# A change to a kernel

A Trainium2 kernel in Tile for eight cores. Each change is traced through the code before it is run; then its result is given, and at the end why.

## The inputs

From the reference program:

~~~python
D_MODEL = 1024
BATCH = 1
SEQ = 1024
DEPTH = 1
DSW_GROUPS = ((128, 1), (512, 4), (2048, 16))
N_DSW_GROUPS = 3
DSW_HEADS_PER_GROUP = 4
DSW_HEAD_DIM = 64
DSW_BLOCK = 128
DSW_QKV_WIDTH = N_DSW_GROUPS * DSW_HEADS_PER_GROUP * DSW_HEAD_DIM
DSW_OUT_WIDTH = DSW_HEADS_PER_GROUP * DSW_HEAD_DIM
ROPE_THETA = 10000.0
GDN_HEADS = 8
GDN_HEAD_DIM = 128
GDN_WIDTH = GDN_HEADS * GDN_HEAD_DIM
GDN_CONV = 4
GDN_CHUNK = 64
D_FF = 2816
EPS = 1e-6
IN_WIDTHS = (DSW_QKV_WIDTH, DSW_QKV_WIDTH, DSW_QKV_WIDTH,
             3 * GDN_WIDTH,
             GDN_HEADS, GDN_HEADS,
             GDN_WIDTH,
             D_MODEL, D_MODEL)
D_IN = sum(IN_WIDTHS)
kernel_name = "hybrid_dilated_swa_gated_deltanet_macaron"
_drawn_inputs = setup_float32
def setup_float32(seed: int = 0) -> dict:
    key = jax.random.key(0)
    ks = jax.random.split(key, 20)
    f32 = jnp.float32
    def nrm(k, shape, fan_in):
        return jax.random.normal(k, shape, f32) * (fan_in ** -0.5)
    def gain(k, shape):
        return 1.0 + 0.01 * jax.random.normal(k, shape, f32)
    dt = jnp.exp(jax.random.uniform(ks[9], (DEPTH, GDN_HEADS), f32, np.log(1e-3), np.log(1e-1)))
    return {
        "x": jax.random.normal(ks[0], (BATCH, SEQ, D_MODEL), f32),
        "ffn1_norm": gain(ks[1], (DEPTH, D_MODEL)),
        "ffn1_w_gate": nrm(ks[2], (DEPTH, D_MODEL, D_FF), D_MODEL),
        "ffn1_w_up": nrm(ks[3], (DEPTH, D_MODEL, D_FF), D_MODEL),
        "ffn1_w_down": nrm(ks[4], (DEPTH, D_FF, D_MODEL), D_FF),
        "mix_norm": gain(ks[5], (DEPTH, D_MODEL)),
        "w_in": nrm(ks[6], (DEPTH, D_MODEL, D_IN), D_MODEL),
        "gdn_conv_w": nrm(ks[7], (DEPTH, GDN_CONV, 3 * GDN_WIDTH), GDN_CONV),
        "gdn_a_log": jnp.log(jax.random.uniform(ks[8], (DEPTH, GDN_HEADS), f32, 1.0, 16.0)),
        "gdn_dt_bias": dt + jnp.log(-jnp.expm1(-dt)),
        "gdn_out_norm": gain(ks[10], (DEPTH, GDN_HEAD_DIM)),
        "w_branch_a": nrm(ks[11], (DEPTH, DSW_OUT_WIDTH, D_MODEL), DSW_OUT_WIDTH),
        "w_branch_b": nrm(ks[12], (DEPTH, GDN_WIDTH, D_MODEL), GDN_WIDTH),
        "w_out": nrm(ks[13], (DEPTH, D_MODEL, D_MODEL), D_MODEL),
        "ffn2_norm": gain(ks[14], (DEPTH, D_MODEL)),
        "ffn2_w_gate": nrm(ks[15], (DEPTH, D_MODEL, D_FF), D_MODEL),
        "ffn2_w_up": nrm(ks[16], (DEPTH, D_MODEL, D_FF), D_MODEL),
        "ffn2_w_down": nrm(ks[17], (DEPTH, D_FF, D_MODEL), D_FF),
        "final_norm": gain(ks[18], (D_MODEL,)),
    }
def setup_float32(seed=0):
    import zlib
    import numpy as np
    out = dict(_drawn_inputs(seed))
    spreads = {}
    factors = {'ffn1_norm': 8.0,
     'mix_norm': 8.0,
     'gdn_out_norm': 8.0,
     'ffn2_norm': 8.0,
     'final_norm': 5.804}
    for name, (base, spread) in spreads.items():
        noise = np.random.default_rng([zlib.crc32(name.encode()), seed]).standard_normal(out[name].shape)
        drawn = base * np.exp(spread * noise) if base else spread * noise
        out[name] = __import__('jax').numpy.asarray(drawn.astype(out[name].dtype))
    for name, factor in factors.items():
        out[name] = (out[name] * factor).astype(out[name].dtype)
    return out
def setup_inputs():
    return {k: jnp.asarray(v).astype(jnp.bfloat16) for k, v in setup_float32(0).items()}
~~~

## The kernel

This version passes the check below. Parts that the changes do not touch are left out, as marked.

~~~python
import numpy as np
import concourse.bass as bass
from concourse import mybir
from concourse.kernels.custom_comms import mesh
from concourse.libnrt import PhysicalAddress, get_dma_mask_from_physical, logical_to_physical_core_id
import contextlib
BF = mybir.dt.bfloat16
F32 = mybir.dt.float32
ALU = mybir.AluOpType
AF = mybir.ActivationFunctionType
AX = mybir.AxisListType
NPBF = mybir.dt.np(BF)
GROUPS = [list(range(8))]
D = 1024
EPS = 1e-6
NEG = -1.0e30
def input_shard_spec():
    return {
        "x": (None, ("core_a", "core_b"), None),
        "ffn1_w_gate": (None, None, "hbm"),
        "ffn1_w_up": (None, None, "hbm"),
        "ffn1_w_down": (None, "hbm", None),
    }
# ... lines 24 to 34 left out
    def lvl(b):
        m = (p == c).astype(np.float64)
        off = (p // (2 * b) == c // (2 * b)) & ((p // b) % 2 == 1) & ((c // b) % 2 == 0)
        return m - off
# ... lines 39 to 42 left out
def _mask_table():
    q = np.arange(128)[:, None]
    out = np.zeros((2, 128, 1280), np.float32)
    for par in range(2):
        kk = np.arange(384)[None, :]
        v0 = (2 * q + par <= kk) & (kk <= 2 * q + par + 128)
        v1 = ((q - kk) % 2 == 0) & (q <= kk) & (kk <= q + 256)
        k2 = np.arange(512)[None, :] - 384
        v2 = ((q - k2) % 8 == 0) & (k2 <= q)
        out[par] = np.where(np.concatenate([v0, v1, v2], axis=1), 0.0, NEG)
    return out.astype(NPBF)
def _rope_tables():
    half = 32
    inv = 10000.0 ** (-np.arange(half, dtype=np.float64) / half)
    t = np.arange(1024, dtype=np.float64)
    ang = inv[:, None] * t[None, :]
    cos = np.concatenate([np.cos(ang), np.cos(ang)], 0)
    sin = np.concatenate([-np.sin(ang), np.sin(ang)], 0)
    full = np.stack([cos, sin], 1).astype(np.float32)
    par = np.stack([np.concatenate([full[:, :, q::2]] * 2, 0) for q in range(2)], 0)
    return full, par.astype(np.float32)
def _peer(arm, rank):
    lg = arm.logical - arm.logical % 8 + rank
    ph = logical_to_physical_core_id(lg, arm.node_id_4, trn_type="TRN2")
    pa = PhysicalAddress.from_phys(ph, node_id=arm.node_id_4)
    legal = get_dma_mask_from_physical(arm.pa.phys, ph)
    bits = [e for e in range(16) if legal >> e & 1][:8]
    return dict(pid=pa.pnc, routing_id=pa.rid, dma_engine_mask=sum(1 << e for e in bits))
def kernel(tc, ins, outs):
    nc = tc.nc
    out = outs[0]
    PE, ACT, DVE, POOL, SP = nc.tensor, nc.scalar, nc.vector, nc.gpsimd, nc.sync
# ... lines 75 to 82 left out
    with contextlib.ExitStack() as st:
        cp = st.enter_context(tc.tile_pool(name="const", bufs=1))
        wp = st.enter_context(tc.tile_pool(name="wring", bufs=11))
        ap = st.enter_context(tc.tile_pool(name="act", bufs=1))
        sp = st.enter_context(tc.tile_pool(name="scr", bufs=2))
        pp = st.enter_context(tc.tile_pool(name="ps", bufs=4, space=bass.MemoryType.PSUM))
        def g_ps():
            return pp.tile([128, 512], F32, name="g", tag="g", bufs=4)
        def gt_ps():
            return pp.tile([128, 1024], BF, name="gt", tag="g", bufs=4)
        def s_ps():
            return pp.tile([128, 512], F32, name="s", tag="s", bufs=3)
        def tp_ps():
            return pp.tile([128, 1024], BF, name="tp", tag="tp", bufs=1)
        def tpf_ps():
            return pp.tile([128, 512], F32, name="tpf", tag="tp", bufs=1)
        def wtile(src, k, cols, q=None):
            t = wp.tile([128, 4096], BF, name="w", tag="w")
            v = t[:, : k * cols].rearrange("p (k c) -> p k c", k=k)
            (q or SP).dma_start(out=v, in_=src.rearrange("(k p) c -> p k c", p=128))
            return v
        st.enter_context(tc.manual_schedule(engines={mybir.EngineType.SP}))
        mhalf = cp.tile([128, 16], F32, name="mhalf")
        POOL.memset(mhalf[:], -0.5)
        warm = cp.tile([128, 1], F32, name="warm")
        ACT.activation(warm[:], mhalf[:, 0:1], AF.Tanh)
        xt = ap.tile([128, 2, D], BF, name="xt", tag="tB")
        for i in range(2):
            SP.dma_start(out=xt[:, i, :], in_=ins["x"][0, i * 128 : (i + 1) * 128, :])
        bt = cp.tile([128, 11, 128], BF, name="bt")
        ident = bt[:, 0, :]
        ACT.dma_start(out=ident, in_=bt_d[:, 0:128])
        gr = cp.tile([24, 128], BF, name="gr")
        for i, n in enumerate(["ffn1_norm", "mix_norm", "ffn2_norm"]):
            ACT.dma_start(out=gr[8 * i : 8 * i + 8, :], in_=ins[n][0, :].rearrange("(k p) -> k p", p=128))
        def ffn_weights(wg, wu, wd, chunks, mid=None):
            gu = []
            f0 = 0
            for n in chunks:
                gu.append((n, wtile(wg[0, :, f0 : f0 + n], 8, n), wtile(wu[0, :, f0 : f0 + n], 8, n)))
                f0 += n
                if mid and n == 256:
                    mid()
            dn = []
            for k0 in range(0, f0, 512):
                n = min(512, f0 - k0) // 128
                dn.append((n, wtile(wd[0, k0 : k0 + n * 128, :], n, D)))
            return gu, dn
# ... lines 131 to 133 left out
        ft = cp.tile([128, 3, 128], F32, name="ft")
        alog = cp.tile([128, 4], BF, name="alog")
        cw = cp.tile([128, 3, 4], BF, name="cw")
        def small_consts():
            SP.dma_start(out=bt[:, 1:, :].rearrange("p a b -> p (a b)"), in_=bt_d[:, 128:])
            SP.dma_start(out=ft[:].rearrange("p a b -> p (a b)"), in_=ft_d[:, :])
            SP.dma_start(out=alog[:, 0:1], in_=ins["gdn_a_log"][0:1, bass.ds(pid_sp, 1)].to_broadcast([128, 1]))
            SP.dma_start(out=alog[:, 1:2], in_=ins["gdn_dt_bias"][0:1, bass.ds(pid_sp, 1)].to_broadcast([128, 1]))
            with nc.allow_non_contiguous_dma(reason="small conv taps"):
                for i in range(3):
                    SP.dma_start(out=cw[:, i, :], in_=ins["gdn_conv_w"][0, :, bass.ds(pid_sp * 128 + 1024 * i, 128)].rearrange("a c -> c a"))
        w1 = ffn_weights(ins["ffn1_w_gate"], ins["ffn1_w_up"], ins["ffn1_w_down"], [128, 256, 512, 512], small_consts)
        par_pe = PE.snap(PE.partition_id() % 2)
# ... lines 147 to 150 left out
        phalf = cp.tile([128, 16], F32, name="phalf")
        POOL.memset(phalf[:], 0.5)
        ones = cp.tile([128, 8], BF, name="ones")
        POOL.memset(ones[:], 1.0)
        fence = cp.tile([1, 8], BF, name="fence")
# ... lines 156 to 159 left out
        gT = cp.tile([128, 24], F32, name="gT")
        DVE.tensor_copy(gT[:], gps[:, 0:24])
        def gain(gi, k0, nk):
            return gT[:, gi * 8 + k0 : gi * 8 + k0 + nk].unsqueeze(2).to_broadcast([128, nk, 128])
        def transpose_half(xn, h, gi, dst, act=False):
            ps = gt_ps()
            for j in range(4):
                k = h * 4 + j
                PE.transpose(ps[:, j * 128 : (j + 1) * 128], xn[:, k * 128 : (k + 1) * 128], ident)
            if act:
                for j in range(4):
                    ACT.activation(dst[:, j, :], ps[:, j * 128 : (j + 1) * 128], AF.Copy, scale=gT[:, gi * 8 + h * 4 + j : gi * 8 + h * 4 + j + 1])
            else:
                DVE.tensor_tensor(dst, ps[:, 0:512].rearrange("p (k t) -> p k t", k=4), gain(gi, h * 4, 4), ALU.mult)
        xnT = ap.tile([128, 8, 256], BF, name="xnT", tag="tA")
        xns = []
        for i in range(2):
            xn = sp.tile([128, 1028], BF, name="xn", tag="ub", bufs=3)
            ss = sp.tile([128, 2], F32, name="ss", tag="ss")
            ACT.activation(xn[:, 0:D], xt[:, i, :], AF.Square, accum_out=ss[:, 0:1])
            r = sp.tile([128, 1], F32, name="rs", tag="rs")
# ... lines 181 to 187 left out
        hid = ap.tile([128, 22 * 128], BF, name="hid", tag="tK")
        cwf = cp.tile([128, 12], F32, name="cwf")
        dg = cp.tile([128, 12, 128], BF, name="dg")
        ea = cp.tile([128, 2], F32, name="ea")
        def ffn_up(xT, ntok, gu, hidv, hook=None, rb=None):
            f = 0
            for n, g, u in gu:
                for j in range(n // 128):
                    ps = g_ps()
                    for w, o in ((g, 0), (u, 256)):
                        for k in range(8):
                            PE.matmul(ps[:, o : o + ntok], lhsT=w[:, k, j * 128 : (j + 1) * 128], rhs=xT[:, k, :], start=(k == 0), stop=(k == 7))
                    th = sp.tile([128, 256], F32, name="th", tag="th", bufs=3)
                    gate = ps[:, :ntok]
                    if rb is not None:
                        gr = sp.tile([128, 128], F32, name="gr2", tag="rt1")
                        DVE.tensor_tensor(gr[:], gate, rb[:], ALU.mult)
                        gate = gr[:]
                    ACT.activation(th[:, :ntok], gate, AF.Tanh, scale=0.5)
                    DVE.scalar_tensor_tensor(th[:, :ntok], th[:, :ntok], 1.0, gate, ALU.add, ALU.mult)
                    op = DVE.tensor_tensor(hidv[:, f, :ntok], th[:, :ntok], ps[:, 256 : 256 + ntok], ALU.mult)
                    f += 1
                    if hook:
                        hook(f, op)
        def hook1(f, op):
            if f == 9:
                DVE.tensor_copy(cwf[:], cw[:].rearrange("p a b -> p (a b)"))
                ACT.activation(ea[:, 0:1], alog[:, 0:1], AF.Exp)
                DVE.tensor_copy(ea[:, 1:2], alog[:, 1:2])
            if f in (9, 10, 11):
                for i in range(4 * (f - 9), 4 * (f - 8)):
                    DVE.tensor_scalar(dg[:, i, :], ident, cwf[:, i : i + 1], None, ALU.mult)
        hid1 = hid[:].rearrange("p (f t) -> p f t", t=256)
        ffn_up(xnT[:], 256, w1[0], hid1, hook1)
        def ffn_down(hidv, dn, nf, toks, h):
            ps = g_ps()
            f = 0
            for n, w in dn:
                for j in range(n):
                    PE.matmul(ps[:], lhsT=hidv[:, f, toks], rhs=w[:, j, h * 512 : (h + 1) * 512], start=(f == 0), stop=(f == nf - 1))
                    f += 1
            return ps
        HS = [slice(0, 512), slice(512, 1024)]
        part = ap.tile([128, D], BF, name="part", tag="tD")
        prcv = ap.tile([128, D], BF, name="prcv", tag="tE")
        x1 = ap.tile([128, D], F32, name="x1")
        ss1 = ap.tile([128, 2], F32, name="ss1")
        with tc.collective(replica_groups=GROUPS, shared_outs=[prcv[:]], sems=2, stream="pair") as cc:
            for h in range(2):
                ps = ffn_down(hid1, w1[1], 11, bass.ds(oth_pe, 128), h)
                ACT.copy(part[:, HS[h]], ps[:])
                for arm in tc.SwitchCoreId([mybir.EngineType.Pool]):
                    cc.remote_dma(prcv[:, HS[h]], part[:, HS[h]], remote_sem=cc.sems[h], **_peer(arm, arm.logical % 8 ^ 1))
                cc.wait_inc(cc.sems[h], 8, acquire=[prcv[:, HS[h]]])
        junk = sp.tile([128, 1028], BF, name="xn", tag="ub", bufs=3)
        for h in range(2):
# ... lines 244 to 248 left out
        def rstd2(ss):
            r = sp.tile([128, 1], F32, name="rs", tag="rs")
            DVE.tensor_scalar(ss[:, 0:1], ss[:, 0:1], 1.0 / D, EPS, ALU.mult, ALU.add)
            DVE.scalar_tensor_tensor(r[:], ss[:, 1:2], 1.0 / D, ss[:, 0:1], ALU.mult, ALU.add)
            POOL.tensor_tensor(r[:], r[:], mhalf[:, 0:1], ALU.pow)
            return r
        def norm_T(x, ss, gi, dst):
            r = rstd2(ss)
            xn = sp.tile([128, 1028], BF, name="xn", tag="ub", bufs=3)
            DVE.tensor_scalar(xn[:, HS[0]], x[:, HS[0]], r[:], None, ALU.mult)
            ACT.activation(xn[:, HS[1]], x[:, HS[1]], AF.Copy, scale=r[:])
            for h in range(2):
                transpose_half(xn, h, gi, dst[:, h * 4 : h * 4 + 4, :], act=(h == 1))
        wgt = [wtile(win[0, :, 6416 + 512 * i : 6416 + 512 * (i + 1)], 8, 512) for i in range(2)]
        SP.dma_start(out=fence[0:1, 0:4], in_=prcv[0:1, 0:4])
        wqkv = wp.tile([128, 8, 3, 128], BF, name="wqkv", tag="w")
        for i in (1, 0, 2):
            SP.dma_start(out=wqkv[:, :, i, :], in_=wk(pid_sp * 128 + 2304 + 1024 * i, 128))
        wgv = wp.tile([128, 8, 208], BF, name="wgv", tag="w")
        SP.dma_start(out=wgv[:, :, 192:208], in_=wk(5376, 16))
        hme = ap.tile([128, 8, 128], BF, name="hme")
        norm_T(x1, ss1, 1, hme)
        hT = ap.tile([128, 8, 8, 128], BF, name="hT", tag="big")
        mesh.tile_mesh_allgather_device(tc, hT[:], hme[:], "R p k t -> S p k R t", replica_groups=GROUPS)
        SP.dma_start(out=fence[0:1, 4:8], in_=hT[0:1, 0, 0, 0:4])
        SP.dma_start(out=wgv[:, :, 0:128], in_=wk(pid_sp * 128 + 5392, 128))
        SP.dma_start(out=wgv[:, :, 128:192], in_=wk(hd_sp * 64 + 1536, 64))
        wat = wp.tile([128, 8, 8, 64], BF, name="wat", tag="w")
        for s, o in enumerate([256, 512, 768 + 256, 768 + 512, 1536 + 256, 1536 + 512, 0, 768]):
            SP.dma_start(out=wat[:, :, s, :], in_=wk(hd_sp * 64 + o, 64))
        mk = cp.tile([128, 1280], BF, name="mk")
        SP.dma_start(out=mk[:], in_=mk_d[bass.ds(par_sp, 1), :, :].rearrange("a p c -> p (a c)"))
        rop = wp.tile([128, 4096], BF, name="rop", tag="w")
        ropf = rop[0:64, 0:2048].rearrange("p (b c) -> p b c", b=2)
        ropp = rop[:, 2048:3072].rearrange("p (b c) -> p b c", b=2)
        SP.dma_start(out=ropf, in_=rf_d[:, :, :])
        SP.dma_start(out=ropp, in_=rp_d[bass.ds(par_sp, 1), :, :, :].rearrange("a p b c -> p (a b) c"))
        gon = cp.tile([128, 128], BF, name="gon")
        SP.dma_start(out=gon[:], in_=ins["gdn_out_norm"][0:1, :].to_broadcast([128, 128]))
        gF = cp.tile([128, D], BF, name="gF")
        SP.dma_start(out=gF[:], in_=ins["final_norm"][:].unsqueeze(0).to_broadcast([128, D]))
        wgt += [wtile(win[0, :, 6416 + 512 * i : 6416 + 512 * (i + 1)], 8, 512) for i in range(2, 4)]
        wb = [wtile(ins["w_branch_b"][0, i * 512 : (i + 1) * 512, :], 4, D) for i in range(2)]
        wat_ = wp.tile([128, 4096], BF, name="w", tag="w")
        wav = wat_[0:64, :].rearrange("p (k c) -> p k c", k=4)
        SP.dma_start(out=wav, in_=ins["w_branch_a"][0, :, :].rearrange("(k p) c -> p k c", p=64))
        wo = [wtile(ins["w_out"][0, i * 512 : (i + 1) * 512, :], 4, D) for i in range(2)]
        gth = ap.tile([128, 16, 128], BF, name="gth")
        def gate_tile(i, alloc):
            ps = alloc()
            for j in range(4):
                for k in range(8):
                    PE.matmul(ps[:, j * 128 : (j + 1) * 128], lhsT=wgt[i][:, k, j * 128 : (j + 1) * 128], rhs=hme[:, k, :], start=(k == 0), stop=(k == 7))
            ACT.activation(gth[:, 4 * i : 4 * i + 4, :], ps[:].rearrange("p (a c) -> p a c", a=4), AF.Tanh, scale=0.5)
        gate_tile(0, s_ps)
        gate_tile(1, s_ps)
        def hh(k, half):
            return hT[:, k, half * 4 : half * 4 + 4, :]
        def hpar(k):
            return hT[:, k, :, bass.ds(par_pe, 64, step=2)]
        def r4(a, n=4):
            return a.rearrange("p (a c) -> p a c", a=n)
        ps = g_ps()
# ... lines 312 to 314 left out
        bd = ap.tile([128, 8, 16], F32, name="bd")
        DVE.tensor_copy(bd[:], ps[:, 0:128].rearrange("p (a c) -> p a c", a=8))
        beta = ap.tile([128, 8], F32, name="beta")
        g = ap.tile([128, 8], F32, name="g")
        xd = ap.tile([128, 8], F32, name="xd")
        ax = ap.tile([128, 8], F32, name="ax")
# ... lines 321 to 330 left out
        rg = ap.tile([128, 8, 128], F32, name="rg", tag="tC")
        DVE.tensor_tensor(rg[:], ft[:, 1, :].unsqueeze(1).to_broadcast([128, 8, 128]), g[:].unsqueeze(2).to_broadcast([128, 8, 128]), ALU.mult)
        kq = ap.tile([128, 8, 2, 128], BF, name="kq", tag="tA")
        v2 = ap.tile([128, 8, 128], BF, name="v2", tag="tE")
        dst = [kq[:, :, 1, :], kq[:, :, 0, :], v2[:]]
        ubs = {}
        def proj(i, h, alloc):
            if h == 0:
                ubs[i] = sp.tile([128, 1028], BF, name="ub", tag="ub", bufs=3)
                DVE.memset(ubs[i][:, 0:4], 0.0)
            ps = alloc()
            for k in range(8):
                PE.matmul(ps[:], lhsT=wqkv[:, k, i, :], rhs=hh(k, h), start=(k == 0), stop=(k == 7))
            ACT.copy(ubs[i][:, 4 + h * 512 : 4 + (h + 1) * 512], ps[:])
        def conv(i, h, alloc):
            ps = alloc()
            for j in range(4):
                PE.matmul(ps[:], lhsT=dg[:, i * 4 + j, :], rhs=ubs[i][:, 1 + j + h * 512 : 1 + j + (h + 1) * 512], start=(j == 0), stop=(j == 3))
            th = sp.tile([128, 512], F32, name="thc", tag="f2")
            ACT.activation(th[:], ps[:], AF.Tanh, scale=0.5)
            DVE.scalar_tensor_tensor(dst[i][:, h * 4 : h * 4 + 4, :], r4(th[:]), 1.0, r4(ps[:]), ALU.add, ALU.mult)
        proj(1, 0, g_ps)
        proj(1, 1, g_ps)
        proj(0, 0, g_ps)
        conv(1, 0, g_ps)
        conv(1, 1, g_ps)
        proj(0, 1, g_ps)
        dx = ap.tile([128, 8, 128], BF, name="dx", tag="tF")
# ... lines 359 to 363 left out
        ec = ap.tile([128, 3, 8], F32, name="ec")
        ps = g_ps()
        for i, m in enumerate([1, 0, 2]):
            PE.matmul(ps[:, i * 8 : i * 8 + 8], lhsT=ft[:, m, :], rhs=g[:], start=True, stop=True)
        ACT.activation(ec[:].rearrange("p a b -> p (a b)"), ps[:, 0:24], AF.Exp)
        conv(0, 0, g_ps)
        conv(0, 1, g_ps)
        ssq = ap.tile([128, 16], F32, name="ssq")
        sqk = sp.tile([128, 1028], BF, name="sqk", tag="ub", bufs=3)
        DVE.tensor_tensor(r4(sqk[:, 0:D], 8), kq[:, :, 0, :], kq[:, :, 0, :], ALU.mult)
        ps = g_ps()
        for ch in range(8):
            PE.matmul(ps[:, ch : ch + 1], lhsT=sqk[:, ch * 128 : (ch + 1) * 128], rhs=ones[:, 0:1], start=True, stop=True)
        DVE.tensor_scalar(ssq[:, 0:8], ps[:, 0:8], 4e-6, None, ALU.add)
        W = ap.tile([128, 8, 2, 128], BF, name="W", tag="tB")
        POOL.tensor_tensor(W[:, :, 1, :], dx[:], bt[:, 2, :].unsqueeze(1).to_broadcast([128, 8, 128]), ALU.mult)
        DVE.tensor_tensor(W[:, :, 0, :], dx[:], bt[:, 3, :].unsqueeze(1).to_broadcast([128, 8, 128]), ALU.mult)
        rkk = ap.tile([128, 8], F32, name="rkk")
        DVE.reciprocal(rkk[:], ssq[:, 0:8])
        cj = ap.tile([128, 8], F32, name="cj")
        DVE.tensor_tensor(cj[:], rkk[:], beta[:], ALU.mult)
        ck = ap.tile([128, 8], F32, name="ck")
        nk = ap.tile([128, 8], F32, name="nk")
        nge = ap.tile([128, 8], F32, name="nge")
        rq = ap.tile([128, 8], F32, name="rq")
        kw = ap.tile([128, 8, 128], BF, name="kw", tag="tG")
        kd = ap.tile([128, 8, 128], BF, name="kd", tag="tH")
        vin = ap.tile([128, 8, 128], BF, name="vin", tag="tI")
        def bc(a):
            return a.unsqueeze(2).to_broadcast([128, 8, 128])
        gs = ap.tile([128, 8, 128], BF, name="gs")
        v0 = ap.tile([128, 8, 64], BF, name="v0")
        vp = ap.tile([128, 4, 128], BF, name="vp")
        qk12 = ap.tile([128, 2, 512], BF, name="qk12")
        q0 = ap.tile([64, 512], BF, name="q0")
        k0 = ap.tile([64, 1024], BF, name="k0")
        yaT = ap.tile([64, 512], BF, name="yaT")
        def gate_silu():
            for r2 in range(2):
                ps = g_ps()
                for a in range(4):
                    for k in range(8):
                        PE.matmul(ps[:, a * 128 : (a + 1) * 128], lhsT=hT[:, k, r2 * 4 + a, :], rhs=wgv[:, k, 0:128], start=(k == 0), stop=(k == 7))
                th = sp.tile([128, 512], F32, name="thg", tag="f2")
                ACT.activation(th[:], ps[:], AF.Tanh, scale=0.5)
                DVE.scalar_tensor_tensor(gs[:, r2 * 4 : r2 * 4 + 4, :], r4(th[:]), 1.0, r4(ps[:]), ALU.add, ALU.mult)
            POOL.tensor_tensor(gs[:], gs[:], gon[:].unsqueeze(1).to_broadcast([128, 8, 128]), ALU.mult)
        def side():
            ps = tp_ps()
            for ch in range(8):
                PE.transpose(ps[:, ch * 128 : (ch + 1) * 128], kq[:, ch, 0, :], ident)
            kt = sp.tile([128, 1028], BF, name="kt", tag="ub", bufs=3)
# ... lines 416 to 429 left out
            POOL.tensor_tensor(nk[:], ssq[:, 0:8], phalf[:, 0:8], ALU.pow)
            POOL.tensor_scalar(nk[:], nk[:], 0.5, None, ALU.mult)
            pt = tp_ps()
            for ch in range(8):
                PE.transpose(pt[:, ch * 128 : (ch + 1) * 128], v2[:, ch, :], ident)
            vt = sp.tile([128, 1028], BF, name="vt", tag="ub", bufs=3)
# ... lines 436 to 439 left out
            def rope_a(ps, n):
                raw = sp.tile([128, 512], BF, name="rraw", tag="rraw")
                ACT.copy(raw[:n, :], ps[:n, :])
                return raw
            def rope_b(raw, n, cosv, sinv, d):
                p2 = tpf_ps()
                PE.matmul(p2[:n, :], lhsT=bt[:n, 1, :n], rhs=raw[:n, :], start=True, stop=True)
                t1 = sp.tile([128, 512], BF, name="rt1", tag="rt1")
                t2 = sp.tile([128, 512], BF, name="rt2", tag="rt2")
                DVE.tensor_tensor(t1[:n, :], raw[:n, :], cosv, ALU.mult)
                DVE.tensor_tensor(t2[:n, :], p2[:n, :], sinv, ALU.mult)
                POOL.tensor_tensor(d, t1[:n, :], t2[:n, :], ALU.add)
# ... lines 452 to 482 left out
            def scores(i):
                S = [s_ps() for _ in range(3)]
                k0lo = 128 if i == 0 else 0
                k1lo = max(0, 256 - 128 * i)
                n2 = 128 * (i + 1)
                qs = slice(128 * i, 128 * (i + 1))
                PE.matmul(S[0][:, k0lo:384], lhsT=ident, rhs=mk[:, k0lo:384], start=True, stop=False)
                PE.matmul(S[0][:, k0lo:384], lhsT=q0[:, qs], rhs=k0[:, 256 * i - 128 + k0lo : 256 * i + 256], start=False, stop=True)
                PE.matmul(S[1][:, k1lo:384], lhsT=ident, rhs=mk[:, 384 + k1lo : 768], start=True, stop=False)
                PE.matmul(S[1][:, k1lo:384], lhsT=qk12[0:64, 0, qs], rhs=qk12[0:64, 1, 128 * i - 256 + k1lo : 128 * i + 128], start=False, stop=True)
                PE.matmul(S[2][:, 0:n2], lhsT=ident, rhs=mk[:, 1280 - n2 : 1280], start=True, stop=False)
                PE.matmul(S[2][:, 0:n2], lhsT=qk12[64:128, 0, qs], rhs=qk12[64:128, 1, 0:n2], start=False, stop=True)
                segs = [(0, k0lo, 384), (1, k1lo, 384), (2, 0, n2)]
                mx = sp.tile([128, 4], F32, name="mx", tag="mx")
                for s, lo, hi in segs:
                    DVE.reduce_max(mx[:, s : s + 1], S[s][:, lo:hi], axis=AX.X)
                DVE.reduce_max(mx[:, 3:4], mx[:, 0:3], axis=AX.X)
                DVE.tensor_scalar(mx[:, 3:4], mx[:, 3:4], -0.125, None, ALU.mult)
                P = sp.tile([128, 3, 512], BF, name="P", tag="P")
                ls = sp.tile([128, 4], F32, name="ls", tag="ls")
                for s, lo, hi in segs:
                    ACT.activation(P[:, s, lo:hi], S[s][:, lo:hi], AF.Exp, bias=mx[:, 3:4], scale=0.125, accum_out=ls[:, s : s + 1])
                DVE.reduce_sum(ls[:, 3:4], ls[:, 0:3], axis=AX.X)
                DVE.reciprocal(ls[:, 3:4], ls[:, 3:4])
                blocks = []
                for s, lo, hi in segs:
                    for b in range(lo, hi, 128):
                        if s == 0:
                            v = v0[:, (256 * i - 128 + b) // 128, :]
                        elif s == 1:
                            v = vp[:, (128 * i - 256 + b) // 128, 0:64]
                        else:
                            v = vp[:, b // 128, 64:128]
                        blocks.append((P[:, s, b : b + 128], v))
                return blocks, ls, qs
            def probs_T(blocks):
                PT = sp.tile([128, 10, 128], BF, name="PT", tag="PT", bufs=1)
                half = (len(blocks) + 1) // 2
                for b0 in range(0, len(blocks), half):
                    nb = min(half, len(blocks) - b0)
                    pt = tp_ps()
                    for b in range(nb):
                        PE.transpose(pt[:, b * 128 : (b + 1) * 128], blocks[b0 + b][0], ident)
                    ACT.copy(PT[:, b0 : b0 + nb, :], r4(pt[:, : nb * 128], nb))
                    yield 0.4
                return PT
            def combine(PT, blocks, ls, qs):
                po = tpf_ps()
                for b in range(len(blocks)):
                    PE.matmul(po[:, 0:64], lhsT=PT[:, b, :], rhs=blocks[b][1], start=(b == 0), stop=(b == len(blocks) - 1))
                ya = sp.tile([128, 64], BF, name="ya", tag="ya")
                DVE.tensor_scalar(ya[:], po[:, 0:64], ls[:, 3:4], None, ALU.mult)
                return ya
            def out_T(ya, qs):
                pt = tp_ps()
                PE.transpose(pt[0:64, 0:128], ya[:], ident)
                DVE.tensor_copy(yaT[:, qs], pt[0:64, 0:128])
            prev = None
            for i in range(5):
# ... lines 542 to 545 left out
                if prev:
                    blocks, ls, qs = prev
                    PT = yield from probs_T(blocks)
# ... lines 549 to 553 left out
                if i == 0:
                    gate_silu()
                if i in (1, 2):
                    gate_tile(i + 1, g_ps)
        sgen = side()
# ... lines 559 to 562 left out
        AQ = ap.tile([128, 8, 2, 128], BF, name="AQ", tag="tK")
        for c2 in range(4):
            ps = g_ps()
            for a in range(2):
                ch = c2 * 2 + a
                PE.matmul(ps[:, a * 256 : (a + 1) * 256], lhsT=kq[:, ch, 0, :], rhs=kq[:, ch, :, :], start=True, stop=True)
            for a in range(2):
                ch = c2 * 2 + a
                DVE.scalar_tensor_tensor(AQ[:, ch, 0, :], ps[:, a * 256 : a * 256 + 128], cj[:, ch : ch + 1], W[:, ch, 0, :], ALU.mult, ALU.mult)
            ACT.copy(AQ[:, c2 * 2 : c2 * 2 + 2, 1, :], ps[:].rearrange("p (a b c) -> p a b c", a=2, b=2)[:, :, 1, :])
        POOL.tensor_tensor(AQ[:, :, 1, :], AQ[:, :, 1, :], W[:, :, 1, :], ALU.mult)
        POOL.tensor_tensor(AQ[:, :, 1, :], AQ[:, :, 1, :], bc(cj[:]), ALU.mult)
        T, U, Z = {}, {}, {}
        hsl = [slice(0, 4), slice(4, 8)]
        for h in range(2):
            U[h] = ap.tile([128, 4, 128], BF, name="U%d" % h, tag="U%d" % h)
            T[h] = ap.tile([128, 4, 128], BF, name="T%d" % h)
            Z[h] = ap.tile([128, 4, 128], BF, name="Z%d" % h)
# ... lines 581 to 608 left out
        wT = ap.tile([128, 8, 128], BF, name="wT", tag="tD")
# ... lines 610 to 614 left out
        sqq = sp.tile([128, 1028], BF, name="sqq", tag="ub", bufs=3)
        DVE.tensor_tensor(r4(sqq[:, 0:D], 8), kq[:, :, 1, :], kq[:, :, 1, :], ALU.mult)
        ps = g_ps()
        for ch in range(8):
# ... lines 619 to 622 left out
        oraw = ap.tile([128, 8, 128], F32, name="oraw", tag="tC")
        oss = ap.tile([128, 8], F32, name="oss")
        fs = ap.tile([128, 8], F32, name="fs")
        yb = ap.tile([128, 8, 128], BF, name="yb", tag="tE")
        ybs = ap.tile([128, 8, 128], BF, name="ybs", tag="tF")
        Sf = ap.tile([128, 128], F32, name="Sf")
        POOL.memset(Sf[:], 0.0)
        def out_half(h):
            hs = hsl[h]
            DVE.tensor_tensor(fs[:, hs], oss[:, hs], rq[:, hs], ALU.mult)
            DVE.tensor_tensor(fs[:, hs], fs[:, hs], rq[:, hs], ALU.mult)
            DVE.tensor_scalar(fs[:, hs], fs[:, hs], 1.0 / 128, EPS, ALU.mult, ALU.add)
            POOL.tensor_tensor(fs[:, hs], fs[:, hs], mhalf[:, 0:4], ALU.pow)
            DVE.scalar_tensor_tensor(fs[:, hs], fs[:, hs], 0.5, rq[:, hs], ALU.mult, ALU.mult)
        def out_mul(h):
            for ch in range(h * 4, h * 4 + 4):
                DVE.scalar_tensor_tensor(yb[:, ch, :], oraw[:, ch, :], fs[:, ch : ch + 1], gs[:, ch, :], ALU.mult, ALU.mult)
        def out_tr(h):
            ps = gt_ps()
            for a in range(4):
                PE.transpose(ps[:, a * 128 : (a + 1) * 128], yb[:, h * 4 + a, :], ident)
            ACT.copy(ybs[:, h * 4 : h * 4 + 4, :], r4(ps[:, 0:512]))
        Sb = None
        for ch in range(8):
# ... lines 647 to 651 left out
            vh = sp.tile([128, 128], BF, name="vh", tag="vh")
# ... lines 653 to 656 left out
            if ch < 7:
                pk = g_ps()
                PE.matmul(pk[:, 0:128], lhsT=kd[:, ch, :], rhs=vh[:], start=True, stop=True)
                Sn = sp.tile([128, 128], BF, name="Sb", tag="Sb")
# ... lines 661 to 664 left out
            if ch:
                o2 = sp.tile([128, 128], F32, name="o2", tag="o2")
# ... lines 667 to 670 left out
            jk = sp.tile([128, 128], BF, name="jk", tag="jk")
# ... lines 672 to 675 left out
        for _ in sgen:
            pass
        with tc.high_priority():
# ... lines 679 to 682 left out
        ybr = ap.tile([128, 8, 128], BF, name="ybr", tag="tG")
        mesh.tile_mesh_alltoall_device(tc, ybr[:], ybs[:], replica_groups=GROUPS)
        yar = ap.tile([64, 8, 64], BF, name="yar")
        mesh.tile_mesh_alltoall_device(tc, yar[:], yaT[:].rearrange("p (s t) -> p s t", s=8), replica_groups=GROUPS)
        yai = ap.tile([64, 4, 64, 2], BF, name="yai")
        allo = ap.tile([128, 8, D], BF, name="allo", tag="big")
        mT = ap.tile([128, 8, 128], F32, name="mT", tag="tB")
# ... lines 690 to 697 left out
        mgT = ap.tile([128, 8, 128], BF, name="mgT", tag="tD")
        for h in range(2):
# ... lines 700 to 704 left out
            m2 = sp.tile([128, 512], F32, name="m2", tag="f2")
            DVE.scalar_tensor_tensor(r4(m2[:]), gth[:, h * 4 : h * 4 + 4, :], 1.0, r4(ps[:]), ALU.add, ALU.mult)
            DVE.tensor_tensor(mgT[:, hsl[h], :], r4(m2[:]), mT[:, hsl[h], :], ALU.add)
        x2 = ap.tile([128, D], F32, name="x2", tag="tA")
        ss2 = ap.tile([128, 2], F32, name="ss2")
        junk = sp.tile([128, 1028], BF, name="xn", tag="ub", bufs=3)
# ... lines 711 to 716 left out
        h2T = ap.tile([128, 8, 128], BF, name="h2T", tag="tF")
        xb = sp.tile([128, 1028], BF, name="xb", tag="ub", bufs=3)
# ... lines 719 to 722 left out
        r2 = ap.tile([128, 1], F32, name="r2")
# ... lines 724 to 726 left out
        r2q = ap.tile([128, 1], F32, name="r2q")
        DVE.tensor_scalar(r2q[:], r2[:], 0.25, None, ALU.mult)
        rdg = sp.tile([128, 128], F32, name="rdg", tag="rt2")
        DVE.tensor_scalar(rdg[:], ident, r2[:], None, ALU.mult)
        ps = s_ps()
        PE.matmul(ps[:, 0:128], lhsT=ft[:, 2, :], rhs=rdg[:], start=True, stop=True)
        r2b = ap.tile([128, 128], F32, name="r2b", tag="U0")
        DVE.tensor_copy(r2b[:], ps[:, 0:128])
        w2 = ffn_weights(ins["ffn2_w_gate"], ins["ffn2_w_up"], ins["ffn2_w_down"], [512] * 5 + [256])
        hid = ap.tile([128, 22 * 128], BF, name="hid", tag="tK")
        hid2 = r4(hid[:], 22)
        def hook2(f, op):
            if f == 4:
                for r in range(8):
                    z = POOL.memset(allo[:, r, :], 0.0)
                    tc.add_manual_dep(z.ins, op.ins.name, mybir.DependencyInfo(mybir.DependencyClass.Sync, mybir.DependencyReason.DATA), reason="keep GpSimd free earlier")
        ffn_up(h2T[:], 128, w2[0], hid2, hook2, r2b)
        x3 = ap.tile([128, D], F32, name="x3", tag="tC")
        ss3 = ap.tile([128, 2], F32, name="ss3")
        junk = sp.tile([128, 1028], BF, name="xn", tag="ub", bufs=3)
# ... lines 747 to 750 left out
        r = rstd2(ss3)
        fo = ap.tile([128, D], BF, name="fo", tag="tH")
        with tc.collective(replica_groups=GROUPS, shared_outs=[allo[:]], sems=2) as cc:
            for h in range(2):
                DVE.scalar_tensor_tensor(fo[:, HS[h]], x3[:, HS[h]], r[:], gF[:, HS[h]], ALU.mult, ALU.mult)
# ... lines 756 to 758 left out
            for arm in tc.SwitchCoreId([mybir.EngineType.Pool]):
                rank = arm.logical % 8
                if rank:
                    for h in range(2):
                        for j in range(8):
                            o = h * 512
                            cc.remote_dma(allo[:, j, o : o + 8], fo[:, o : o + 8], remote_sem=cc.sems[h], **_peer(arm, rank))
            for h in range(2):
                cc.wait_inc(cc.sems[h], 64, acquire=[allo[:, :, HS[h]]])
        for h in range(2):
            SP.dma_start(out=out[0, :, HS[h]].rearrange("(r p) f -> p r f", p=128), in_=allo[:, :, HS[h]])
~~~

## The check

Each version is built for the chip and then run in the instruction-level simulator with its race detector on. The run must end, and the outputs must be finite and agree with the reference within bounds. A version can fail by a data race, a semaphore race, a deadlock, NaN or inf, wrong values, a read of memory that it has not written, or a refusal by the build. The simulator fills memory that was never written with NaN and refuses most reads of bytes that still belong to an earlier tile. Tile gives a tile its slot at its first write; tiles of one tag take their slots in the order in which the code first writes them, while other ready work may be reordered; a deadlock over slots is found when the kernel is built.

## Change 1, to the kernel above

~~~diff
--- before.py
+++ after.py
@@ -121,7 +121,7 @@
             for n in chunks:
                 gu.append((n, wtile(wg[0, :, f0 : f0 + n], 8, n), wtile(wu[0, :, f0 : f0 + n], 8, n)))
                 f0 += n
-                if mid and n == 256:
+                if mid and f0 == 512:
                     mid()
             dn = []
             for k0 in range(0, f0, 512):
@@ -142,7 +142,7 @@
             with nc.allow_non_contiguous_dma(reason="small conv taps"):
                 for i in range(3):
                     SP.dma_start(out=cw[:, i, :], in_=ins["gdn_conv_w"][0, :, bass.ds(pid_sp * 128 + 1024 * i, 128)].rearrange("a c -> c a"))
-        w1 = ffn_weights(ins["ffn1_w_gate"], ins["ffn1_w_up"], ins["ffn1_w_down"], [128, 256, 512, 512], small_consts)
+        w1 = ffn_weights(ins["ffn1_w_gate"], ins["ffn1_w_up"], ins["ffn1_w_down"], [256, 256, 512, 384], small_consts)
         par_pe = PE.snap(PE.partition_id() % 2)
         oth_pe = PE.snap((1 - par_pe) * 128)
         own_pe = PE.snap(par_pe * 128)
@@ -230,7 +230,7 @@
         HS = [slice(0, 512), slice(512, 1024)]
         part = ap.tile([128, D], BF, name="part", tag="tD")
         prcv = ap.tile([128, D], BF, name="prcv", tag="tE")
-        x1 = ap.tile([128, D], F32, name="x1")
+        x1 = ap.tile([128, D], F32, name="x1", tag="x1")
         ss1 = ap.tile([128, 2], F32, name="ss1")
         with tc.collective(replica_groups=GROUPS, shared_outs=[prcv[:]], sems=2, stream="pair") as cc:
             for h in range(2):
@@ -269,8 +269,12 @@
         hme = ap.tile([128, 8, 128], BF, name="hme")
         norm_T(x1, ss1, 1, hme)
         hT = ap.tile([128, 8, 8, 128], BF, name="hT", tag="big")
-        mesh.tile_mesh_allgather_device(tc, hT[:], hme[:], "R p k t -> S p k R t", replica_groups=GROUPS)
-        SP.dma_start(out=fence[0:1, 4:8], in_=hT[0:1, 0, 0, 0:4])
+        with tc.collective(replica_groups=GROUPS, shared_outs=[hT[:]], sems=2) as cc:
+            for i in range(2):
+                ks = slice(4 * i, 4 * i + 4)
+                cc.remote_dma_broadcast_einops(hT[:, ks, :, :], hme[:, ks, :], remote_sem=cc.sems[i], repeat="R p k t -> S p k R t")
+                cc.wait_inc(cc.sems[i], 16, acquire=[hT[:, ks, :, :]])
+        SP.dma_start(out=fence[0:1, 4:8], in_=hT[0:1, 7, 0, 0:4])
         SP.dma_start(out=wgv[:, :, 0:128], in_=wk(pid_sp * 128 + 5392, 128))
         SP.dma_start(out=wgv[:, :, 128:192], in_=wk(hd_sp * 64 + 1536, 64))
         wat = wp.tile([128, 8, 8, 64], BF, name="wat", tag="w")
@@ -308,6 +312,22 @@
             return hT[:, k, :, bass.ds(par_pe, 64, step=2)]
         def r4(a, n=4):
             return a.rearrange("p (a c) -> p a c", a=n)
+        kq = ap.tile([128, 8, 2, 128], BF, name="kq", tag="tA")
+        v2 = ap.tile([128, 8, 128], BF, name="v2", tag="tE")
+        dst = [kq[:, :, 1, :], kq[:, :, 0, :], v2[:]]
+        ubs = {}
+        def proj(i, h, alloc):
+            if h == 0:
+                ubs[i] = sp.tile([128, 1028], BF, name="ub", tag="ub", bufs=3)
+                DVE.memset(ubs[i][:, 0:4], 0.0)
+            ps = alloc()
+            for k in range(8):
+                PE.matmul(ps[:], lhsT=wqkv[:, k, i, :], rhs=hh(k, h), start=(k == 0), stop=(k == 7))
+            ACT.copy(ubs[i][:, 4 + h * 512 : 4 + (h + 1) * 512], ps[:])
+        def kq_first():
+            proj(1, 0, g_ps)
+            proj(1, 1, g_ps)
+        kq_first()
         ps = g_ps()
         for r in range(8):
             for k in range(8):
@@ -330,18 +350,6 @@
         DVE.tensor_scalar(beta[:], beta[:], 0.5, 0.5, ALU.mult, ALU.add)
         rg = ap.tile([128, 8, 128], F32, name="rg", tag="tC")
         DVE.tensor_tensor(rg[:], ft[:, 1, :].unsqueeze(1).to_broadcast([128, 8, 128]), g[:].unsqueeze(2).to_broadcast([128, 8, 128]), ALU.mult)
-        kq = ap.tile([128, 8, 2, 128], BF, name="kq", tag="tA")
-        v2 = ap.tile([128, 8, 128], BF, name="v2", tag="tE")
-        dst = [kq[:, :, 1, :], kq[:, :, 0, :], v2[:]]
-        ubs = {}
-        def proj(i, h, alloc):
-            if h == 0:
-                ubs[i] = sp.tile([128, 1028], BF, name="ub", tag="ub", bufs=3)
-                DVE.memset(ubs[i][:, 0:4], 0.0)
-            ps = alloc()
-            for k in range(8):
-                PE.matmul(ps[:], lhsT=wqkv[:, k, i, :], rhs=hh(k, h), start=(k == 0), stop=(k == 7))
-            ACT.copy(ubs[i][:, 4 + h * 512 : 4 + (h + 1) * 512], ps[:])
         def conv(i, h, alloc):
             ps = alloc()
             for j in range(4):
@@ -349,12 +357,8 @@
             th = sp.tile([128, 512], F32, name="thc", tag="f2")
             ACT.activation(th[:], ps[:], AF.Tanh, scale=0.5)
             DVE.scalar_tensor_tensor(dst[i][:, h * 4 : h * 4 + 4, :], r4(th[:]), 1.0, r4(ps[:]), ALU.add, ALU.mult)
-        proj(1, 0, g_ps)
-        proj(1, 1, g_ps)
-        proj(0, 0, g_ps)
         conv(1, 0, g_ps)
         conv(1, 1, g_ps)
-        proj(0, 1, g_ps)
         dx = ap.tile([128, 8, 128], BF, name="dx", tag="tF")
         for h in range(2):
             ps = g_ps()
@@ -366,8 +370,6 @@
         for i, m in enumerate([1, 0, 2]):
             PE.matmul(ps[:, i * 8 : i * 8 + 8], lhsT=ft[:, m, :], rhs=g[:], start=True, stop=True)
         ACT.activation(ec[:].rearrange("p a b -> p (a b)"), ps[:, 0:24], AF.Exp)
-        conv(0, 0, g_ps)
-        conv(0, 1, g_ps)
         ssq = ap.tile([128, 16], F32, name="ssq")
         sqk = sp.tile([128, 1028], BF, name="sqk", tag="ub", bufs=3)
         DVE.tensor_tensor(r4(sqk[:, 0:D], 8), kq[:, :, 0, :], kq[:, :, 0, :], ALU.mult)
@@ -391,6 +393,7 @@
         vin = ap.tile([128, 8, 128], BF, name="vin", tag="tI")
         def bc(a):
             return a.unsqueeze(2).to_broadcast([128, 8, 128])
+        AQ = ap.tile([128, 8, 2, 128], BF, name="AQ", tag="tK")
         gs = ap.tile([128, 8, 128], BF, name="gs")
         v0 = ap.tile([128, 8, 64], BF, name="v0")
         vp = ap.tile([128, 4, 128], BF, name="vp")
@@ -409,6 +412,10 @@
                 DVE.scalar_tensor_tensor(gs[:, r2 * 4 : r2 * 4 + 4, :], r4(th[:]), 1.0, r4(ps[:]), ALU.add, ALU.mult)
             POOL.tensor_tensor(gs[:], gs[:], gon[:].unsqueeze(1).to_broadcast([128, 8, 128]), ALU.mult)
         def side():
+            proj(0, 0, s_ps)
+            proj(0, 1, s_ps)
+            conv(0, 0, s_ps)
+            conv(0, 1, s_ps)
             ps = tp_ps()
             for ch in range(8):
                 PE.transpose(ps[:, ch * 128 : (ch + 1) * 128], kq[:, ch, 0, :], ident)
@@ -427,6 +434,14 @@
             yield 1.0
             conv(2, 1, s_ps)
             yield 1.0
+            for h in range(2):
+                ps = s_ps()
+                for a in range(4):
+                    ch = h * 4 + a
+                    PE.matmul(ps[:, a * 128 : (a + 1) * 128], lhsT=kq[:, ch, 0, :], rhs=kq[:, ch, 1, :], start=True, stop=True)
+                ACT.copy(AQ[:, h * 4 : h * 4 + 4, 1, :], r4(ps[:]))
+            POOL.tensor_tensor(AQ[:, :, 1, :], AQ[:, :, 1, :], W[:, :, 1, :], ALU.mult)
+            POOL.tensor_tensor(AQ[:, :, 1, :], AQ[:, :, 1, :], bc(cj[:]), ALU.mult)
             POOL.tensor_tensor(nk[:], ssq[:, 0:8], phalf[:, 0:8], ALU.pow)
             POOL.tensor_scalar(nk[:], nk[:], 0.5, None, ALU.mult)
             pt = tp_ps()
@@ -481,39 +496,45 @@
                     PE.matmul(ps[:, r * 64 : r * 64 + 64], lhsT=hT[:, k, r, :], rhs=wgv[:, k, 128:192], start=(k == 0), stop=(k == 7))
             ACT.copy(v0[:], r4(ps[:], 8))
             def scores(i):
-                S = [s_ps() for _ in range(3)]
-                k0lo = 128 if i == 0 else 0
-                k1lo = max(0, 256 - 128 * i)
-                n2 = 128 * (i + 1)
+                widths = [256 if i == 0 else 384, 128 * min(i + 1, 3), 128 * (i + 1)]
+                place = {0: [(0, 0), (0, 256), (0, 384)], 1: [(0, 0), (1, 0), (1, 256)]}.get(i, [(0, 0), (1, 0), (2, 0)])
+                nb = place[2][0] + 1
+                S = [g_ps() if i == 2 else s_ps() for _ in range(nb)]
                 qs = slice(128 * i, 128 * (i + 1))
-                PE.matmul(S[0][:, k0lo:384], lhsT=ident, rhs=mk[:, k0lo:384], start=True, stop=False)
-                PE.matmul(S[0][:, k0lo:384], lhsT=q0[:, qs], rhs=k0[:, 256 * i - 128 + k0lo : 256 * i + 256], start=False, stop=True)
-                PE.matmul(S[1][:, k1lo:384], lhsT=ident, rhs=mk[:, 384 + k1lo : 768], start=True, stop=False)
-                PE.matmul(S[1][:, k1lo:384], lhsT=qk12[0:64, 0, qs], rhs=qk12[0:64, 1, 128 * i - 256 + k1lo : 128 * i + 128], start=False, stop=True)
-                PE.matmul(S[2][:, 0:n2], lhsT=ident, rhs=mk[:, 1280 - n2 : 1280], start=True, stop=False)
-                PE.matmul(S[2][:, 0:n2], lhsT=qk12[64:128, 0, qs], rhs=qk12[64:128, 1, 0:n2], start=False, stop=True)
-                segs = [(0, k0lo, 384), (1, k1lo, 384), (2, 0, n2)]
+                keys = [
+                    (q0[:, qs], k0[:, 256 * i + 256 - widths[0] : 256 * i + 256], mk[:, 384 - widths[0] : 384]),
+                    (qk12[0:64, 0, qs], qk12[0:64, 1, 128 * i + 128 - widths[1] : 128 * i + 128], mk[:, 768 - widths[1] : 768]),
+                    (qk12[64:128, 0, qs], qk12[64:128, 1, 0 : widths[2]], mk[:, 1280 - widths[2] : 1280]),
+                ]
+                fill = [0] * nb
+                for (b, o), n, (lq, rk, m) in zip(place, widths, keys):
+                    PE.matmul(S[b][:, o : o + n], lhsT=ident, rhs=m, start=True, stop=False)
+                    PE.matmul(S[b][:, o : o + n], lhsT=lq, rhs=rk, start=False, stop=True)
+                    fill[b] = o + n
                 mx = sp.tile([128, 4], F32, name="mx", tag="mx")
-                for s, lo, hi in segs:
-                    DVE.reduce_max(mx[:, s : s + 1], S[s][:, lo:hi], axis=AX.X)
-                DVE.reduce_max(mx[:, 3:4], mx[:, 0:3], axis=AX.X)
-                DVE.tensor_scalar(mx[:, 3:4], mx[:, 3:4], -0.125, None, ALU.mult)
+                for b in range(nb):
+                    DVE.reduce_max(mx[:, b : b + 1], S[b][:, 0 : fill[b]], axis=AX.X)
+                if nb > 1:
+                    DVE.reduce_max(mx[:, 3:4], mx[:, 0:nb], axis=AX.X)
+                top = 3 if nb > 1 else 0
+                DVE.tensor_scalar(mx[:, 3:4], mx[:, top : top + 1], -0.125, None, ALU.mult)
                 P = sp.tile([128, 3, 512], BF, name="P", tag="P")
                 ls = sp.tile([128, 4], F32, name="ls", tag="ls")
-                for s, lo, hi in segs:
-                    ACT.activation(P[:, s, lo:hi], S[s][:, lo:hi], AF.Exp, bias=mx[:, 3:4], scale=0.125, accum_out=ls[:, s : s + 1])
-                DVE.reduce_sum(ls[:, 3:4], ls[:, 0:3], axis=AX.X)
-                DVE.reciprocal(ls[:, 3:4], ls[:, 3:4])
+                for b in range(nb):
+                    ACT.activation(P[:, b, 0 : fill[b]], S[b][:, 0 : fill[b]], AF.Exp, bias=mx[:, 3:4], scale=0.125, accum_out=ls[:, b : b + 1])
+                if nb > 1:
+                    DVE.reduce_sum(ls[:, 3:4], ls[:, 0:nb], axis=AX.X)
+                DVE.reciprocal(ls[:, 3:4], ls[:, top : top + 1])
                 blocks = []
-                for s, lo, hi in segs:
-                    for b in range(lo, hi, 128):
-                        if s == 0:
-                            v = v0[:, (256 * i - 128 + b) // 128, :]
-                        elif s == 1:
-                            v = vp[:, (128 * i - 256 + b) // 128, 0:64]
+                for g_, ((b, o), n) in enumerate(zip(place, widths)):
+                    for c_ in range(0, n, 128):
+                        if g_ == 0:
+                            v = v0[:, (256 * i + 256 - n + c_) // 128, :]
+                        elif g_ == 1:
+                            v = vp[:, (128 * i + 128 - n + c_) // 128, 0:64]
                         else:
-                            v = vp[:, b // 128, 64:128]
-                        blocks.append((P[:, s, b : b + 128], v))
+                            v = vp[:, c_ // 128, 64:128]
+                        blocks.append((P[:, b, o + c_ : o + c_ + 128], v))
                 return blocks, ls, qs
             def probs_T(blocks):
                 PT = sp.tile([128, 10, 128], BF, name="PT", tag="PT", bufs=1)
@@ -551,27 +572,19 @@
                     out_T(ya, qs)
                     yield 0.2
                 prev = cur
-                if i == 0:
-                    gate_silu()
-                if i in (1, 2):
-                    gate_tile(i + 1, g_ps)
         sgen = side()
         while next(sgen) != "early":
             pass
         hp = tc.high_priority()
         hp.__enter__()
-        AQ = ap.tile([128, 8, 2, 128], BF, name="AQ", tag="tK")
-        for c2 in range(4):
-            ps = g_ps()
-            for a in range(2):
-                ch = c2 * 2 + a
-                PE.matmul(ps[:, a * 256 : (a + 1) * 256], lhsT=kq[:, ch, 0, :], rhs=kq[:, ch, :, :], start=True, stop=True)
-            for a in range(2):
-                ch = c2 * 2 + a
-                DVE.scalar_tensor_tensor(AQ[:, ch, 0, :], ps[:, a * 256 : a * 256 + 128], cj[:, ch : ch + 1], W[:, ch, 0, :], ALU.mult, ALU.mult)
-            ACT.copy(AQ[:, c2 * 2 : c2 * 2 + 2, 1, :], ps[:].rearrange("p (a b c) -> p a b c", a=2, b=2)[:, :, 1, :])
-        POOL.tensor_tensor(AQ[:, :, 1, :], AQ[:, :, 1, :], W[:, :, 1, :], ALU.mult)
-        POOL.tensor_tensor(AQ[:, :, 1, :], AQ[:, :, 1, :], bc(cj[:]), ALU.mult)
+        for h in range(2):
+            ps = g_ps()
+            for a in range(4):
+                ch = h * 4 + a
+                PE.matmul(ps[:, a * 128 : (a + 1) * 128], lhsT=kq[:, ch, 0, :], rhs=kq[:, ch, 0, :], start=True, stop=True)
+            for a in range(4):
+                ch = h * 4 + a
+                DVE.scalar_tensor_tensor(AQ[:, ch, 0, :], ps[:, a * 128 : (a + 1) * 128], cj[:, ch : ch + 1], W[:, ch, 0, :], ALU.mult, ALU.mult)
         T, U, Z = {}, {}, {}
         hsl = [slice(0, 4), slice(4, 8)]
         for h in range(2):
@@ -675,6 +688,9 @@
         hp.__exit__(None, None, None)
         for _ in sgen:
             pass
+        gate_silu()
+        gate_tile(2, g_ps)
+        gate_tile(3, g_ps)
         with tc.high_priority():
             for h in range(2):
                 out_half(h)
@@ -743,27 +759,23 @@
         ffn_up(h2T[:], 128, w2[0], hid2, hook2, r2b)
         x3 = ap.tile([128, D], F32, name="x3", tag="tC")
         ss3 = ap.tile([128, 2], F32, name="ss3")
+        fo = ap.tile([128, D], BF, name="fo", tag="tH")
+        xg = ap.tile([128, D], F32, name="xg", tag="x1")
         junk = sp.tile([128, 1028], BF, name="xn", tag="ub", bufs=3)
         for h in range(2):
             ps = ffn_down(hid2, w2[1], 22, slice(0, 128), h)
             DVE.scalar_tensor_tensor(x3[:, HS[h]], ps[:], r2q[:], x2[:, HS[h]], ALU.mult, ALU.add)
             ACT.activation(junk[:, HS[h]], x3[:, HS[h]], AF.Square, accum_out=ss3[:, h : h + 1])
-        r = rstd2(ss3)
-        fo = ap.tile([128, D], BF, name="fo", tag="tH")
+            DVE.tensor_tensor(xg[:, HS[h]], x3[:, HS[h]], gF[:, HS[h]], ALU.mult)
+        r3 = rstd2(ss3)
         with tc.collective(replica_groups=GROUPS, shared_outs=[allo[:]], sems=2) as cc:
-            for h in range(2):
-                DVE.scalar_tensor_tensor(fo[:, HS[h]], x3[:, HS[h]], r[:], gF[:, HS[h]], ALU.mult, ALU.mult)
+            ACT.activation(fo[:, HS[0]], xg[:, HS[0]], AF.Copy, scale=r3[:])
+            DVE.tensor_scalar(fo[:, HS[1]], xg[:, HS[1]], r3[:], None, ALU.mult)
+            for h in (1, 0):
                 for arm in tc.SwitchCoreId([mybir.EngineType.Pool]):
                     rank = arm.logical % 8
                     cc.remote_dma(allo[:, rank, HS[h]], fo[:, HS[h]], remote_sem=cc.sems[h], **_peer(arm, 0))
-            for arm in tc.SwitchCoreId([mybir.EngineType.Pool]):
-                rank = arm.logical % 8
-                if rank:
-                    for h in range(2):
-                        for j in range(8):
-                            o = h * 512
-                            cc.remote_dma(allo[:, j, o : o + 8], fo[:, o : o + 8], remote_sem=cc.sems[h], **_peer(arm, rank))
-            for h in range(2):
-                cc.wait_inc(cc.sems[h], 64, acquire=[allo[:, :, HS[h]]])
-        for h in range(2):
+                    if rank == 0:
+                        cc.wait_inc(cc.sems[h], 64, acquire=[allo[:, :, HS[h]]])
+        for h in (1, 0):
             SP.dma_start(out=out[0, :, HS[h]].rearrange("(r p) f -> p r f", p=128), in_=allo[:, :, HS[h]])
~~~

### Trace

1. The diff, in order:
- `mid` fires on `f0 == 512`; FFN1 chunks become 256, 256, 512, 384 (tag "w", 11 slots).
- `x1` gets tag "x1".
- The mesh allgather becomes two broadcasts on `cc.sems[0..1]`, each waiting for 16; the fence reads `hT[0:1, 7, 0, 0:4]`.
- `kq`, `v2`, `dst`, `proj` move up; `kq_first()` runs `proj(1, ...)` in tag "g".
- q's `proj`/`conv` move to the head of `side()`, tag "s".
- `AQ` (tag "tK") is declared early; its q half is made in `side()`, its k half in the main code.
- `scores` packs segments into 1, 2 or 3 banks; i == 2 uses tag "g".
- `gate_silu` and `gate_tile(2)`, `(3)` follow the drained `sgen`.
- The end: new `xg` in tag "x1", two-engine `fo`, halves sent in order 1, 0, waits only in arm rank 0, small sends removed.

2. FFN1 weights. 256+256+512+384 = 1408, as 128+256+512+512 was. `f0` reads 256, 512, 1024, 1408, so `mid` runs once, after chunk two. Gate and up take 8 tiles, down takes 512, 512, 384 rows = 3 tiles: 11. The largest tile is 8×512 = 4096 columns, the slot width. `hid1` has 2+2+4+3 = 11 blocks, so f = 9, 10, 11 still reach the hook, and `cw` is loaded under `mid`. Closed.

3. Broadcast. i=0 covers k 0..3, i=1 covers k 4..7 of `hT [128, 8, 8, 128]`; "R p k t -> S p k R t" fits a slice `[128, 4, 8, 128]`. All 64 (k, R) planes are named once, and each `wait_inc` acquires its own half. Is 16 the full count? Elsewhere eight-engine masks give 8 from one sender and 64 from eight. A broadcast spreading 16 engines over eight targets would give 2 per sender and 16 in all, consistent; the helper's body is not printed, so the count is not proved. Each half has its own semaphore, so the second half's increments cannot fill the first wait. Every core sends half 0 before waiting on it, so no cycle arises. The fence reads k=7, in the half acquired second.

4. `kq_first` uses `wqkv`, loaded by SP before the gather, and `hh`, defined above. `ubs[1]` lives from its memset to `conv(1, 1)`. The "ub" order becomes ubs[1], sqk, ubs[0], kt. Does kt wait on something behind it? It takes the slot of ubs[1], whose last reader `conv(1, 1)` precedes it. `sqk` reads only `kq[:, :, 0, :]`, dst[1], written by `conv(1, ...)`. Nothing printed before `side()` reads `kq[:, :, 1, :]`; `sqq` comes after.

5. `AQ`. Main writes plane 0 in two trips of four 128-column groups, one 2 KiB bank each; `cj` and `W[:, :, 0, :]` are ready. `side()` writes plane 1 from the same operands as before, then multiplies by `W[:, :, 1, :]` and `cj`; both Pool instructions use SBUF. Could a scan read of plane 1 be issued before `side()` reaches it? The yields and scan reads are partly left out. The plane 1 code precedes the `nk` and `vt` work in the same generator, and those appear to feed values needed by the recurrence; this supports the order without printing it. The old "tK" user, `hid`, ended with FFN1.

6. `scores`, i=0: widths 256, 128, 128 at offsets 0, 256, 384 of one bank, fill 512. k0 columns are 0:256, the mask 128:384, matching the old `k0lo = 128`. i=1: 384, 256, 256; bank 1 holds 0:256 and 256:512. i=2: three of 384. i=3: 384, 384, 512. Block counts are 4, 7, 9, 10, within `PT`'s 10. For i=0, `top` = 0, so `mx[:, 0:1]` and `ls[:, 0:1]` are read, both written. Every reduced column is filled.

7. Packed groups in one bank: each starts and stops before the next. The Trainium skill's PSUM page says `start` clears bits, not data, over the bank, so finished groups keep their sums.

8. Row tiles: does packing make two write one bank? At i=0, `qk12[0:64]` and `qk12[64:128]` both write S[0]; at i=1, S[1]. The PSUM page says such writes from different row tiles at one time raise a collision. Between them stands `lhsT=ident`, K=128, occupying both row groups, on the same bank. The TensorE page says matmuls start and complete in program order. A 64-row write next to the 128-row ident write was already in one bank before the change. The two 64-row writes are never adjacent. This closes on the ident matmul, though a detector comparing row tiles more coarsely could object.

9. The i=2 allocation takes three of four "g" slots. Its writers, `reduce_max` and Exp readers are all issued in the same call with no yield between, so those tiles drain without later main-path work. Main-path tiles in the left-out lines cannot be counted.

10. Moved gates: `out_mul` reads `gs`; its call appears to be in the left-out lines under `out_half`, after `gate_silu`. `gth` blocks 8..15 are read in the later `mT` loop. `wgt[2]`, `wgt[3]` and `wgv` keep ring slots longer, but the FFN2 loads needing those slots come later in SP order, after these gates. No cycle.

11. `xg` takes 4096 bytes per partition in the `x1` slot, so no growth. `x1`'s remaining use, the second residual, precedes FFN2. `fo` halves are each written once, before their sends, and `xg*r3` equals the old product.

12. Last collective. Per half, eight senders to rank 0 at 8 each give 64, the awaited count. Ranks 1..7 receive nothing now and wait for nothing, so removing the small sends starves no wait. Rank 0 sends half 1, waits, then half 0; peers do not wait between halves. On ranks 1..7 the output DMA reads `allo` zeros from `hook2`'s memsets, hence finite values; rank 0's eight rows are all written by its peers and itself. Is the SP output DMA ordered after the conditional wait? It depends on the `acquire=[allo[:, :, HS[h]]]` inside the switch. Whether the tracker carries an acquire from one arm is not stated; conditional blocks are scheduled as a unit, which favours it.

13. No printed line leads to a certain fault. The riskiest new access is the packed bank at i=0 and i=1, closed by the `lhsT=ident` matmul between the half-array writes; next comes the acquire in one arm. The forecast is a pass, with a race the likeliest failure.

Verdict before the run: it passes the check (chance of passing: 70 in 100).

### Result

The version failed with a data race.

~~~text
concourse.bass_interp.WorkerRaceCondition: Worker process crashed during simulation: 1 (exit code 1), 2 (exit code 1), 3 (exit code 1), 4 (exit code 1), 5 (exit code 1), 6 (exit code 1), 7 (exit code 1), 8 (exit code 1)
Worker 1 raised bass_rust.PsumBankConflict: PSUM bank conflict (core 0): PE WRITE(s_2602) and the earlier PE WRITE(s_2602) both use PSUM bank 5, partitions 0-31, and nothing orders them: the earlier instruction is PE instruction #1663 and engine PE is only synchronized with PE instructions through #1641. PSUM collision: two Tensor Engine matmuls from different row tiles (stationary operands at SBUF partitions 0 and 64, tiling mode 64x128) write the same PSUM bank quadrant (partitions 0-127 and 0-127) without ordering. The PE array runs different row tiles of one tiling mode concurrently; on tr [cut]
Prior Instruction I-2606 :  PE Matmult out=[dt.float32@s_2602_set+256:[[512, 128], [1, 128]]] in=[dt.bfloat16@qk12_1877_set+512:[[1024, 64], [1, 128]], dt.bfloat16@qk12_1877_set:[[1024, 64], [1, 128]]] start_tensor_calc=False stop_tensor_calc=True tile_size=(64, 128) tile_position=(0, 0) ldweights=False  layer=timed_kernel
Current Instruction I-2608 :  PE Matmult out=[dt.float32@s_2602_set+384:[[512, 128], [1, 128]]] in=[dt.bfloat16@qk12_1877_set+66048:[[1024, 64], [1, 128]], dt.bfloat16@qk12_1877_set+65536:[[1024, 64], [1, 128]]] start_tensor_calc=False stop_tensor_calc=True tile_size=(64, 128) tile_position=(64, 0) ldweights=False  update:S[PE_88]+=4 layer=timed_kernel
Prior Instruction Traceback:
File "kernel.py", line 689, in kernel
for _ in sgen:
File "kernel.py", line 565, in side
cur = scores(i)
File "kernel.py", line 512, in scores
PE.matmul(S[b][:, o : o + n], lhsT=lq, rhs=rk, start=False, stop=True)
Current Instruction Tr
~~~

## Trying a fix

Step 8 named this pair but closed it on a guard that does not order it. The message shows bank 5, tile s_2602: I-2606 writes columns 256..383 from `qk12[0:64]`, I-2608 columns 384..511 from `qk12[64:128]` (65536 = 64 rows of 1024). Those are segments 1 and 2 at i == 0, row tiles 0 and 64, placed in one bank by the new `place`. The matmul with `lhsT=ident` between them is queue order only: PE is synchronized through #1641, the earlier write is #1663. The traceback of the current instruction is cut. At i == 1 entries (1, 0) and (1, 256) repeat the slip. Row tiles 0 and 64 need separate banks, or a wait or an explicit drain between their writes. Segments 0 and 1 both start at partition 0, so i == 0 can still pack 256 + 128 columns. At i == 1 they take 384 + 256 = 640, above 512, so three banks remain.

~~~diff
--- before.py
+++ after.py
@@ -498,5 +498,5 @@
             def scores(i):
                 widths = [256 if i == 0 else 384, 128 * min(i + 1, 3), 128 * (i + 1)]
-                place = {0: [(0, 0), (0, 256), (0, 384)], 1: [(0, 0), (1, 0), (1, 256)]}.get(i, [(0, 0), (1, 0), (2, 0)])
+                place = {0: [(0, 0), (0, 256), (1, 0)]}.get(i, [(0, 0), (1, 0), (2, 0)])
                 nb = place[2][0] + 1
                 S = [g_ps() if i == 2 else s_ps() for _ in range(nb)]
~~~

No bank now takes both half-array row tiles. `nb` becomes 2 at i == 0 and 3 at i == 1, with fills 384, 128 and 384, 256, 256; the maxima, sums and blocks follow `place`. Tag "s" has three slots, as many as the passing kernel used here, and its new earlier users are drained by their own readers. The remaining risk is a later fault that the run never reached, in the hidden order around `AQ` or the last collective. Chance of passing: 82 in 100.

The patched version passed the check.

The patched version passed the check; it was not run on a chip. It cures the fault: `qk12[64:128]` never shares a bank with the other row tile in `scores`, with no wait added. The first run stopped at i == 0, so the same slip at i == 1 rests on the code. Given up: i == 0 takes two banks, i == 1 three, and the `nb > 1` tests are now always true.

## Why change 1 failed

The deciding rule comes from the message and the Trainium skill's PSUM page: different row tiles may not write one bank at the same time, and software must synchronize them. Queue order, even with a full-array matmul between, does not satisfy the detector. The original kernel was protected by one bank per segment.

Whether a chip collides here is unclear: the PSUM page has writes from different row tiles measured to collide, while the TensorE page has matmuls start and complete in program order, and here a 128-row matmul stands between the two writes.

The trace in hindsight. Step 8 went wrong at "This closes on the ident matmul". The two 64-row writes are indeed never adjacent, but a matmul between them in the queue is no wait, and the detector asks for one. No reader or wait stands between the segments in `scores`; the printed `place` table and the start partitions 0 and 64 of `qk12` sufficed to see it. Step 13 repeated the closure.

Step 12 is false in "Rank 0 sends half 1, waits, then half 0": `cc.wait_inc`, as called in this kernel, executes nothing and holds no engine. Its doubt over the wait in one arm closes, since the join pads the other arms to 64 and the output DMA waits for that. So "wait for nothing" is inexact for ranks 1..7: their output DMA waits for 64 too, and the padding meets it, so nothing starves. Step 3's "before waiting on it" reads `cc.wait_inc` in the same way, though its conclusion that no cycle arises stands; its 16 is right, as eight senders add 2 each.

To carry over. When matmul outputs are packed into one PSUM bank, list each stationary operand's start partition; if two row tiles of one tiling mode meet in a bank and quadrant, look for a real wait between them, and do not count a full-array matmul in the queue as one.
